# Separate slots for the sum-of-squares accumulators and their scratch square in the attention half of a fused block

A Trainium2 kernel in Tile, reviewed for correctness before it was run.

## The reference

~~~python
import jax, jax.numpy as jnp
from jax import lax
import numpy as np
D_MODEL = 2048
BATCH = 1
SEQ = 512
DEPTH = 1
CHUNK = 64
Q_BLOCK = 128
SB_HEADS = 8
SB_HEAD_DIM = 128
SB_WIDTH = SB_HEADS * SB_HEAD_DIM
MLA_HEADS = 8
MLA_NOPE_DIM = 128
MLA_ROPE_DIM = 64
MLA_V_DIM = 128
MLA_Q_RANK = 512
MLA_KV_RANK = 256
MLA_QK_DIM = MLA_NOPE_DIM + MLA_ROPE_DIM
MLA_WIDTH = MLA_HEADS * MLA_V_DIM
MIX_WIDTH = SB_WIDTH + MLA_WIDTH
IN_COLS = 3 * SB_WIDTH + MLA_Q_RANK + MLA_KV_RANK + MLA_ROPE_DIM
D_FF = 5632
CONV_WIDTH = 3
ROPE_THETA = 10000.0
EPS = 1e-6
kernel_name = "hymba_stickbreak_mla_convffn_block"
def rmsnorm(x, g):
    xf = x.astype(jnp.float32)
    y = xf * lax.rsqrt(jnp.mean(xf * xf, axis=-1, keepdims=True) + EPS)
    return (y * g.astype(jnp.float32)).astype(x.dtype)
def rope_tables(positions):
    half = MLA_ROPE_DIM // 2
    inv_freq = ROPE_THETA ** (-jnp.arange(half, dtype=jnp.float32) / half)
    ang = positions.astype(jnp.float32)[..., None] * inv_freq
    return jnp.cos(ang), jnp.sin(ang)
def apply_rope(x, cos, sin):
    x1, x2 = jnp.split(x.astype(jnp.float32), 2, axis=-1)
    return jnp.concatenate([x1 * cos - x2 * sin, x1 * sin + x2 * cos], axis=-1).astype(x.dtype)
def stick_breaking_attention(q, k, v):
    S, Dh = q.shape[1], q.shape[-1]
    scale = Dh ** -0.5
    outs = []
    for q0 in range(0, S, Q_BLOCK):
        q_end = q0 + Q_BLOCK
        z = jnp.einsum('bqhd,bkhd->bhqk', q[:, q0:q_end], k[:, :q_end]).astype(jnp.float32) * scale
        t = q0 + jnp.arange(Q_BLOCK)
        s = jnp.arange(q_end)
        mask = s[None, :] < t[:, None]
        log_1m = jnp.where(mask, -jax.nn.softplus(z), 0.0)
        after = lax.cumsum(log_1m, axis=3, reverse=True) - log_1m
        a = jnp.where(mask, jnp.exp(jax.nn.log_sigmoid(z) + after), 0.0)
        outs.append(jnp.einsum('bhqk,bkhd->bqhd', a.astype(v.dtype), v[:, :q_end]))
    return jnp.concatenate(outs, axis=1)
def mla_attention(q_nope, q_rope, k_nope, k_rope, v):
    S = q_nope.shape[1]
    scale = MLA_QK_DIM ** -0.5
    outs = []
    for q0 in range(0, S, Q_BLOCK):
        q_end = q0 + Q_BLOCK
        s_nope = jnp.einsum('bqhd,bkhd->bhqk', q_nope[:, q0:q_end], k_nope[:, :q_end])
        s_rope = jnp.einsum('bqhd,bkd->bhqk', q_rope[:, q0:q_end], k_rope[:, :q_end])
        scores = (s_nope.astype(jnp.float32) + s_rope.astype(jnp.float32)) * scale
        t_chunk = (q0 + jnp.arange(Q_BLOCK)) // CHUNK
        s_chunk = jnp.arange(q_end) // CHUNK
        mask = s_chunk[None, :] <= t_chunk[:, None]
        p = jax.nn.softmax(jnp.where(mask, scores, -jnp.inf), axis=-1)
        outs.append(jnp.einsum('bhqk,bkhd->bqhd', p.astype(v.dtype), v[:, :q_end]))
    return jnp.concatenate(outs, axis=1)
def causal_depthwise_conv(u, w, b):
    S = u.shape[1]
    up = jnp.pad(u, ((0, 0), (CONV_WIDTH - 1, 0), (0, 0)))
    y = up[:, 0:S] * w[0]
    for j in range(1, CONV_WIDTH):
        y = y + up[:, j:j + S] * w[j]
    return y + b
def setup_inputs(seed: int = 0) -> dict:
    key = jax.random.key(seed)
    ks = jax.random.split(key, 20)
    f32 = jnp.float32
    L = DEPTH
    def wt(k, shape, fan_in):
        return jax.random.normal(k, shape, f32) * fan_in ** -0.5
    def gain(k, shape):
        return 1.0 + 0.02 * jax.random.normal(k, shape, f32)
    x = jax.random.normal(ks[0], (BATCH, SEQ, D_MODEL), f32)
    positions = jnp.tile(jnp.arange(SEQ, dtype=jnp.int32)[None, :], (BATCH, 1))
    return {
        "x": x,
        "positions": positions,
        "g_attn_pre": gain(ks[1], (L, D_MODEL)),
        "w_in": wt(ks[2], (L, D_MODEL, IN_COLS), D_MODEL),
        "g_cq": gain(ks[3], (L, MLA_Q_RANK)),
        "w_uq": wt(ks[4], (L, MLA_Q_RANK, MLA_HEADS * MLA_QK_DIM), MLA_Q_RANK),
        "g_ckv": gain(ks[5], (L, MLA_KV_RANK)),
        "w_ukv": wt(ks[6], (L, MLA_KV_RANK, MLA_HEADS * (MLA_NOPE_DIM + MLA_V_DIM)), MLA_KV_RANK),
        "g_out_sb": gain(ks[7], (L, SB_WIDTH)),
        "g_out_mla": gain(ks[8], (L, MLA_WIDTH)),
        "w_o": wt(ks[9], (L, MIX_WIDTH, D_MODEL), MIX_WIDTH),
        "g_attn_post": gain(ks[10], (L, D_MODEL)),
        "g_ffn_pre": gain(ks[11], (L, D_MODEL)),
        "w_up": wt(ks[12], (L, D_MODEL, 2 * D_FF), D_MODEL),
        "conv_w": wt(ks[13], (L, CONV_WIDTH, 2 * D_FF), CONV_WIDTH),
        "conv_b": 0.02 * jax.random.normal(ks[14], (L, 2 * D_FF), f32),
        "w_down": wt(ks[15], (L, D_FF, D_MODEL), D_FF),
        "g_ffn_post": gain(ks[16], (L, D_MODEL)),
    }
def reference(x, positions, g_attn_pre, w_in, g_cq, w_uq, g_ckv, w_ukv, g_out_sb, g_out_mla,
              w_o, g_attn_post, g_ffn_pre, w_up, conv_w, conv_b, w_down, g_ffn_post):
    B, S, _ = x.shape
    cos, sin = rope_tables(positions)
    split_points = np.cumsum([SB_WIDTH, SB_WIDTH, SB_WIDTH, MLA_Q_RANK, MLA_KV_RANK])
    split_points = split_points.tolist()
    for l in range(DEPTH):
        h = rmsnorm(x, g_attn_pre[l])
        proj = h @ w_in[l]
        q_sb, k_sb, v_sb, c_q, c_kv, k_rope = jnp.split(proj, split_points, axis=-1)
        o_sb = stick_breaking_attention(
            q_sb.reshape(B, S, SB_HEADS, SB_HEAD_DIM),
            k_sb.reshape(B, S, SB_HEADS, SB_HEAD_DIM),
            v_sb.reshape(B, S, SB_HEADS, SB_HEAD_DIM)).reshape(B, S, SB_WIDTH)
        q = (rmsnorm(c_q, g_cq[l]) @ w_uq[l]).reshape(B, S, MLA_HEADS, MLA_QK_DIM)
        q_nope, q_rope = jnp.split(q, [MLA_NOPE_DIM], axis=-1)
        q_rope = apply_rope(q_rope, cos[:, :, None, :], sin[:, :, None, :])
        kv = (rmsnorm(c_kv, g_ckv[l]) @ w_ukv[l]).reshape(B, S, MLA_HEADS, MLA_NOPE_DIM + MLA_V_DIM)
        k_nope, v_mla = jnp.split(kv, [MLA_NOPE_DIM], axis=-1)
        k_rope = apply_rope(k_rope, cos, sin)
        o_mla = mla_attention(q_nope, q_rope, k_nope, k_rope, v_mla).reshape(B, S, MLA_WIDTH)
        mixed = jnp.concatenate([rmsnorm(o_sb, g_out_sb[l]), rmsnorm(o_mla, g_out_mla[l])], axis=-1)
        x = x + rmsnorm(mixed @ w_o[l], g_attn_post[l])
        h = rmsnorm(x, g_ffn_pre[l])
        u = causal_depthwise_conv(h @ w_up[l], conv_w[l], conv_b[l])
        gate, val = jnp.split(u, 2, axis=-1)
        y = (jax.nn.gelu(gate, approximate=True) * val) @ w_down[l]
        x = x + rmsnorm(y, g_ffn_post[l])
    return x
_drawn_inputs = setup_inputs
def setup_inputs(seed=0):
    import zlib
    import numpy as np
    out = dict(_drawn_inputs(seed))
    spreads = {}
    factors = {'g_cq': 5.331,
     'g_ckv': 3.195,
     'g_out_sb': 4.916,
     'g_out_mla': 5.085,
     'g_attn_post': 3.476,
     'g_ffn_pre': 3.5,
     'conv_b': 3.504,
     'g_ffn_post': 5.027}
    for name, (base, spread) in spreads.items():
        noise = np.random.default_rng([zlib.crc32(name.encode()), seed]).standard_normal(out[name].shape)
        drawn = base * np.exp(spread * noise) if base else spread * noise
        out[name] = __import__('jax').numpy.asarray(drawn.astype(out[name].dtype))
    for name, factor in factors.items():
        out[name] = (out[name] * factor).astype(out[name].dtype)
    return out
~~~

## The kernel before

This version deadlocked:

~~~text
DeadlockException: Deadlock detected!
Tile hh_3140 (needed by I-3148, InstActivation from kernel.py::385) is waiting for a slot of tag 'hh' (without tag= or offset=, a tile's tag is its name) of pool 'hp' (bufs=4); all of that tag's slots are held by hh_131, hh_133, hh_135, hh_137.
Tile sq_2714 (needed by I-2715, InstActivation from kernel.py::233) is waiting for a slot of tag 'sq' (without tag= or offset=, a tile's tag is its name) of pool 'at' (bufs=2); all of that tag's slots are held by sq_2706, sq_956.
Tile t_2852 (needed by I-2853, InstTensorTensor from kernel.py::339) is waiting for a slot of tag 't' (without tag= or offset=, a tile's tag is its name) of pool 'at' (bufs=2); all of that tag's slots are held by t_2712, t_2843.
Tile wh_3025 (needed by I-3027, InstTensorCopy from kernel.py::371) is waiting for a slot of tag 'wh' (without tag= or offset=, a tile's tag is its name) of pool 'wp' (bufs=4); all of that tag's slots are held by wh_2874, wh_2904, wh_2934, wh_2964.
Tile wr_3170 (needed by I-3171, InstDMACopy from kernel.py::76) is waiting for a slot of tag 'wr' (without tag= or offset=, a tile's tag is its name) of pool 'wp' (bufs=3); all of that tag's slots are held by wr_3023, wr_3055, wr_3164.
If the tiles on a line above must be live at the same time, raise bufs= for their tag or give some of them another tag.
  line 656, in kernel: with tile.TileContext(nc) as tc:
~~~

~~~python
import math
from contextlib import ExitStack
import concourse.bass as bass
import concourse.tile as tile
from concourse import mybir
from concourse._compat import with_exitstack
from concourse.masks import make_identity
F32 = mybir.dt.float32
R32 = mybir.dt.float32r
BF16 = mybir.dt.bfloat16
I32 = mybir.dt.int32
AF = mybir.ActivationFunctionType
ALU = mybir.AluOpType
AX = mybir.AxisListType
PSUM = bass.MemoryType.PSUM
P = 128
S = 512
NT = S // P
DM = 2048
NK = DM // P
SBW = 1024
QR = 512
KVR = 256
DFF = 5632
NFF = DFF // P
EPS = 1e-6
NEG = -1e30
SB_SCALE = 128 ** -0.5
MLA_SCALE = 192 ** -0.5
FC = 4
G_ATTN, G_CQ, G_CKV, G_SB, G_MLA, G_FFN, C_INVF, C_SGN, C_W = 0, 16, 20, 22, 30, 38, 54, 55, 56
NU = 2 * NFF
NG = C_W + 4 * NU
MAGIC = 1.5 * 2.0 ** 23
TWO_PI = 2.0 * math.pi
def _parts(x):
    a = math.floor(x * 32 + 0.5) / 32
    b = math.floor((x - a) * 2.0 ** 18 + 0.5) / 2.0 ** 18
    return a, b, x - a - b
@with_exitstack
def hymba_block(ctx, tc, x, positions, vecs, w_in, w_uq, w_ukv, w_o, g_attn_post, w_up, w_down,
                g_ffn_post, out):
    nc = tc.nc
    te, ve, sc, po, sy = nc.tensor, nc.vector, nc.scalar, nc.gpsimd, nc.sync
    const = ctx.enter_context(tc.tile_pool(name="const", bufs=1))
    hp = ctx.enter_context(tc.tile_pool(name="hp", bufs=4))
    wp = ctx.enter_context(tc.tile_pool(name="wp", bufs=4))
    sm = ctx.enter_context(tc.tile_pool(name="sm", bufs=8))
    pp = ctx.enter_context(tc.tile_pool(name="pp", bufs=8, space=PSUM))
    def bank():
        return pp.tile([P, 512], F32, tag="ps", name="ps")
    def f(t):
        return t.bitcast(F32)
    ident = const.tile([P, P], F32, name="ident")
    make_identity(nc, ident)
    identb = const.tile([P, P], BF16, name="identb")
    po.tensor_copy(identb, ident)
    ones = const.tile([P, P], F32, name="ones")
    po.memset(ones, 1.0)
    sbmask = const.tile([P, P], BF16, name="sbmask")
    po.memset(sbmask, 0.0)
    po.affine_select(out=sbmask, in_=sbmask, pattern=[[1, P]], compare_op=ALU.is_gt, fill=NEG,
                     base=0, channel_multiplier=-1)
    mlamask = const.tile([P, P], BF16, name="mlamask")
    po.memset(mlamask, 0.0)
    po.memset(mlamask[64:128, 0:64], NEG)
    nhalf = const.tile([P, NT], F32, name="nhalf")
    po.memset(nhalf, -0.5)
    halfpi = const.tile([P, 1], F32, name="halfpi")
    po.memset(halfpi, math.pi / 2)
    gv = const.tile([P, NG], F32, name="gv")
    def gcol(base, i):
        return gv[:, base + i:base + i + 1]
    def load_w(src, r0, kn, c0, cols):
        raw = wp.tile([P, kn, cols], F32, tag="wr", name="wr", bufs=3)
        sy.dma_start(raw, src[r0:r0 + kn * P, c0:c0 + cols].rearrange("(k p) c -> p k c", p=P))
        hi = wp.tile([P, kn, cols], R32, tag="wh", name="wh")
        sc.copy(hi, raw)
        lo = wp.tile([P, kn, cols], R32, tag="wl", name="wl")
        ve.tensor_tensor(lo, raw, f(hi), ALU.subtract)
        return hi, lo
    def three(ps, lh, ll, rh, rl, start, stop):
        te.matmul(ps, lh, rh, start=start, stop=False)
        te.matmul(ps, lh, rl, start=False, stop=False)
        te.matmul(ps, ll, rh, start=False, stop=stop)
    def rstd_of(ss, n):
        m = sm.tile([P, NT], F32, tag="ms", name="ms")
        ve.tensor_scalar(m, ss, 1.0 / n, EPS, ALU.mult, ALU.add)
        r = sm.tile([P, NT], F32, tag="rs", name="rs", bufs=8)
        po.tensor_tensor(r, m, nhalf, ALU.pow)
        return r
    def col_sums(acc):
        ps = bank()
        for t in range(NT):
            te.matmul(ps[:, t:t + 1], acc[:, t * P:(t + 1) * P], ones[:, 0:1], start=True, stop=True)
        return ps[:, 0:NT]
    def bcast(rs, page):
        ps = bank()
        for t in range(NT):
            d = sm.tile([P, P], F32, tag="diag", name="diag", bufs=2)
            ve.tensor_scalar_mul(d, ident, rs[:, t:t + 1])
            te.matmul(ps[:, t * P:(t + 1) * P], ones, d, start=True, stop=True)
        ve.tensor_copy(page, ps)
        return page
    def new_h():
        return [(hp.tile([P, 4, S], R32, tag="hh", name="hh"), hp.tile([P, 4, S], R32, tag="hl", name="hl"))
                for _ in range(4)]
    def wblock(src, c0, h, nk=NK, cols=None):
        banks = [bank(), bank()]
        for kg in range(NK // 4):
            wh, wl = load_w(src, kg * 512, 4, c0, 256)
            hh, hl = h[kg]
            for kk in range(4):
                for m in range(2):
                    ms = slice(m * P, (m + 1) * P)
                    three(banks[m], wh[:, kk, ms], wl[:, kk, ms], hh[:, kk, :], hl[:, kk, :],
                          kg == 0 and kk == 0, kg == 3 and kk == 3)
        return banks
    pool_stack = ExitStack()
    at = pool_stack.enter_context(tc.tile_pool(name="at", bufs=1))
    def page(tag, bufs, dt=F32):
        return at.tile([P, S], dt, tag=tag, name=tag, bufs=bufs)
    def pg_t(dt=F32):
        return page("t", 2, dt)
    def pg_qk(dt=F32):
        return page("qk", 12, dt)
    def pg_v(dt=F32):
        return page("v", 8, dt)
    def pg_o(dt=F32):
        return page("o", 8, dt)
    def pg_om():
        return page("om", 3)
    def pg_s(dt=F32):
        return page("s", 3, dt)
    def pg_at(dt=F32):
        return page("aT", 5, dt)
    def pg_sq():
        return page("sq", 2)
    xs = {}
    ssx = sm.tile([P, 4, NT], F32, tag="ssx", name="ssx", bufs=1)
    for c in range(4):
        for t in range(NT):
            xt = pg_o() if c < 2 else pg_qk()
            sy.dma_start(xt, x[t * P:(t + 1) * P, c * 512:(c + 1) * 512])
            xs[c, t] = xt
        if c == 0:
            sy.dma_start(gv, vecs)
    posi = at.tile([P, S], I32, tag="aT", name="posi", bufs=5)
    sc.dma_start(posi, positions.partition_broadcast(P))
    h = new_h()
    for c in range(4):
        for kk in range(4):
            k = 4 * c + kk
            ps = bank()
            for t in range(NT):
                te.transpose(ps[:, t * P:(t + 1) * P], xs[c, t][:, kk * P:(kk + 1) * P], ident)
            hh, hl = h[c]
            sc.activation(hh[:, kk, :], ps, AF.Copy, scale=gcol(G_ATTN, k))
            ve.scalar_tensor_tensor(hl[:, kk, :], ps, gcol(G_ATTN, k), f(hh[:, kk, :]), ALU.mult, ALU.subtract)
    for c in range(4):
        for t in range(NT):
            junk = pg_t()
            sc.activation(junk, xs[c, t], AF.Square, accum_out=ssx[:, c, t:t + 1])
    ssr = sm.tile([P, NT], F32, tag="ssr", name="ssr", bufs=2)
    ve.tensor_reduce(ssr, ssx.rearrange("p c t -> p t c"), AX.X, ALU.add)
    rx = rstd_of(ssr, DM)
    rx_bc = bcast(rx, page("rx", 1))
    def split(src, hi, lo):
        sc.copy(hi, src)
        ve.tensor_tensor(lo, src, f(hi), ALU.subtract)
    def evac_scaled(ps, bc, pgf):
        t = pg_t()
        ve.tensor_tensor(t, ps, bc, ALU.mult)
        hi, lo = pgf(R32), pgf(R32)
        split(t, hi, lo)
        return hi, lo
    def weighted(a, vget):
        bA, bB, bC = bank(), bank(), bank()
        where = {}
        for j in (3, 2, 1, 0):
            for b in range(j + 1):
                dst = {3: bA[:, b * P:(b + 1) * P], 2: bB[:, b * P:(b + 1) * P], 1: bC[:, b * P:(b + 1) * P],
                       0: bB[:, 384:512]}[j]
                te.transpose(dst, a(b, j), ident)
        hl = []
        for bk, n in ((bA, 512), (bB, 512), (bC, 256)):
            if n == 256:
                both = pg_at(R32)
                hi, lo = both[:, 0:256], both[:, 256:512]
            else:
                hi, lo = pg_at(R32), pg_at(R32)
            sc.copy(hi, bk[:, :n])
            ve.tensor_tensor(lo, bk[:, :n], f(hi), ALU.subtract)
            hl.append((hi, lo))
        o = bank()
        for j, g, c0, n in ((3, 0, 0, 512), (2, 1, 0, 384), (1, 2, 0, 256), (0, 1, 384, 128)):
            vh, vl = vget(j)
            hi, lo = hl[g]
            three(o[:, 0:n], vh, vl, hi[:, c0:c0 + n], lo[:, c0:c0 + n], j == 3, j == 0)
        return o
    def scores(b, dst, pairs, mask, diag):
        k0 = min(b, 2) * P
        n = S - k0
        first = True
        for (qh, ql, kh, kl) in pairs:
            qs = slice(b * P, (b + 1) * P)
            three(dst, qh[:, qs], ql[:, qs], kh[:, k0:S], kl[:, k0:S], first, False)
            first = False
        te.matmul(diag, identb, mask, start=False, stop=True)
    def all_scores(pairs, mask):
        z0, z1, z23 = bank(), bank(), bank()
        scores(0, z0, pairs, mask, z0[:, 0:128])
        scores(1, z1[:, 0:384], pairs, mask, z1[:, 0:128])
        scores(2, z23[:, 0:256], pairs, mask, z23[:, 0:128])
        scores(3, z23[:, 256:512], pairs, mask, z23[:, 384:512])
        return z0, z1, z23
    def aget(a0, a1, a23):
        def get(b, j):
            if b == 0:
                return a0[:, j * P:(j + 1) * P]
            if b == 1:
                return a1[:, (j - 1) * P:j * P]
            if b == 2:
                return a23[:, (j - 2) * P:(j - 1) * P]
            return a23[:, 384:512]
        return get
    def add_sq(acc, src):
        if acc is None:
            acc = pg_sq()
            sc.activation(acc, src, AF.Square)
            return acc
        q = pg_sq()
        sc.activation(q, src, AF.Square)
        po.tensor_tensor(acc, acc, q, ALU.add)
        return acc
    def v_block(vb):
        banks = [bank() for _ in range(NT)]
        for kg in range(NK // 2):
            wh, wl = load_w(w_in, kg * 256, 2, 2 * SBW + vb * 512, 512)
            for kk in range(2):
                k = 2 * kg + kk
                hh, hl = h[k // 4]
                for t in range(NT):
                    ts_ = slice(t * P, (t + 1) * P)
                    a, b = hh[:, k % 4, ts_], hl[:, k % 4, ts_]
                    three(banks[t], a, b, wh[:, kk, :], wl[:, kk, :], k == 0, k == NK - 1)
        res = []
        for t in range(NT):
            hi, lo = pg_v(R32), pg_v(R32)
            sc.activation(hi, banks[t], AF.Copy, scale=rx[:, t:t + 1])
            ve.scalar_tensor_tensor(lo, banks[t], rx[:, t:t + 1], f(hi), ALU.mult, ALU.subtract)
            res.append((hi, lo))
        return res
    def qk_pair(pr):
        q = [evac_scaled(b, rx_bc, pg_qk) for b in wblock(w_in, pr * 256, h)]
        k = [evac_scaled(b, rx_bc, pg_qk) for b in wblock(w_in, SBW + pr * 256, h)]
        return q, k
    o_sb = [None] * 8
    acc_sb = None
    def sb_head(hd, q, k, v):
        nonlocal acc_sb
        z = all_scores([(*q, *k)], sbmask)
        aa = []
        for zi, n in zip(z, (512, 384, 512)):
            om, s = pg_om(), pg_s()
            sc.activation(om[:, :n], zi[:, :n], AF.Sigmoid, scale=-SB_SCALE)
            sc.activation(s[:, :n], zi[:, :n], AF.Sigmoid, scale=SB_SCALE)
            aa.append((om, s, n))
        for i, (om, s, n) in enumerate(aa):
            for c0, c1 in (((0, n),) if i < 2 else ((0, 256), (384, 512))):
                ve.tensor_tensor_scan(om[:, c0:c1], om[:, c0:c1], ones[:, 0:1].broadcast_to([P, c1 - c0]), 1.0, ALU.mult, ALU.mult)
            ve.tensor_tensor(s[:, 1:n], s[:, 1:n], om[:, 0:n - 1], ALU.mult)
        hs = slice((hd % 4) * P, (hd % 4 + 1) * P)
        o = weighted(aget(aa[0][1], aa[1][1], aa[2][1]), lambda j: (v[j][0][:, hs], v[j][1][:, hs]))
        ot = pg_o()
        ve.tensor_copy(ot, o)
        o_sb[hd] = ot
        acc_sb = add_sq(acc_sb, ot)
    def rope_tables():
        def tmp():
            return pg_at()
        ang, a1, a2 = tmp(), tmp(), tmp()
        ve.tensor_copy(ang, posi)
        ve.tensor_scalar_mul(ang, ang, gcol(C_INVF, 0))
        m12, m22 = MAGIC * 2.0 ** 12, MAGIC * 2.0 ** 22
        ve.tensor_scalar_add(a1, ang, m12)
        ve.tensor_scalar_add(a1, a1, -m12)
        ve.tensor_tensor(ang, ang, a1, ALU.subtract)
        ve.tensor_scalar_add(a2, a1, m22)
        ve.tensor_scalar_add(a2, a2, -m22)
        ve.tensor_tensor(a1, a1, a2, ALU.subtract)
        p1, p2, p3 = _parts(TWO_PI)
        kk = tmp()
        def turns(src, fac):
            ve.tensor_scalar(kk, src, fac, MAGIC, ALU.mult, ALU.add)
            ve.tensor_scalar_add(kk, kk, -MAGIC)
        def reduce(r, terms):
            for s_, c_ in terms:
                ve.scalar_tensor_tensor(r, s_, c_, r, ALU.mult, ALU.add)
        turns(ang, 1.0 / TWO_PI)
        reduce(ang, ((kk, -p1), (kk, -p2), (kk, -p3)))
        tt = tmp()
        for src, unit in ((a1, 2.0 ** 12), (a2, 2.0 ** 22)):
            c = math.remainder(unit, TWO_PI)
            ca, cb, cc = (v / unit for v in _parts(c))
            turns(src, c / unit / TWO_PI)
            ve.tensor_scalar_mul(tt, src, ca)
            reduce(tt, ((kk, -p1), (src, cb), (kk, -p2), (src, cc), (kk, -p3)))
            ve.tensor_tensor(ang, ang, tt, ALU.add)
        turns(ang, 1.0 / TWO_PI)
        reduce(ang, ((kk, -p1), (kk, -p2), (kk, -p3)))
        ve.tensor_scalar(ang, ang, 3.1415925, -3.1415925, ALU.min, ALU.max)
        cos, ssin = page("cos", 1), page("ssin", 1)
        sc.activation(ssin, ang, AF.Sin, scale=gcol(C_SGN, 0))
        ve.scalar_tensor_tensor(tt, ang, -1.0, ang, ALU.mult, ALU.max)
        sc.activation(cos, tt, AF.Sin, bias=halfpi, scale=-1.0)
        return cos, ssin
    v = v_block(0)
    cos, ssin = rope_tables()
    q, k = qk_pair(0)
    for i in range(2):
        sb_head(i, q[i], k[i], v)
    q, k = qk_pair(1)
    for i in range(2):
        sb_head(2 + i, q[i], k[i], v)
    q, k = qk_pair(2)
    v = v_block(1)
    for i in range(2):
        sb_head(4 + i, q[i], k[i], v)
    q, k = qk_pair(3)
    for i in range(2):
        sb_head(6 + i, q[i], k[i], v)
    def latent(c0, n, gbase, pgf):
        res, acc = [], None
        for blk in range(n // 2):
            for m, ps in enumerate(wblock(w_in, c0 + blk * 256, h)):
                i = 2 * blk + m
                t = pg_t()
                ve.tensor_tensor(t, ps, rx_bc, ALU.mult)
                acc = add_sq(acc, t)
                hi, lo = pgf(R32), pgf(R32)
                sc.activation(hi, t, AF.Copy, scale=gcol(gbase, i))
                ve.scalar_tensor_tensor(lo, t, gcol(gbase, i), f(hi), ALU.mult, ALU.subtract)
                res.append((hi, lo))
        return res, rstd_of(col_sums(acc), n * P)
    cq, rq = latent(3 * SBW, 4, G_CQ, pg_v)
    ckv, rkv = latent(3 * SBW + QR, 2, G_CKV, lambda dt: page("ckv", 4, dt))
    def rotate(ps, bc, pgf, tag):
        cs, sn = bc
        t, u = pg_t(), pg_t()
        ve.tensor_tensor(t, ps, cs, ALU.mult)
        for qd in range(4):
            src = slice(32 * (qd ^ 1), 32 * (qd ^ 1) + 32)
            ve.tensor_tensor(u[32 * qd:32 * qd + 32, :], ps[src, :], sn[src, :], ALU.mult)
        ve.tensor_tensor(t, t, u, ALU.add)
        hi, lo = pgf(R32), pgf(R32)
        split(t, hi, lo)
        return hi, lo
    def scaled_tables(bc, c2, s2):
        ve.tensor_tensor(c2, cos, bc, ALU.mult)
        ve.tensor_tensor(s2, ssin, bc, ALU.mult)
        return c2, s2
    kr_tab = scaled_tables(rx_bc, page("om", 3), page("om", 3))
    ps = bank()
    for kg in range(2):
        raw = wp.tile([P, 8, 64], F32, tag="wr", name="wr", bufs=3)
        sy.dma_start(raw, w_in[kg * 1024:(kg + 1) * 1024, 3840:3904].rearrange("(k p) c -> p k c", p=P))
        wh = wp.tile([P, 8, 2, 64], R32, tag="wh", name="wh")
        wl = wp.tile([P, 8, 2, 64], R32, tag="wl", name="wl")
        for i in range(2):
            sc.copy(wh[:, :, i, :], raw)
            ve.tensor_tensor(wl[:, :, i, :], raw, f(wh[:, :, i, :]), ALU.subtract)
        for kk in range(8):
            k_ = kg * 8 + kk
            hh, hl = h[k_ // 4]
            three(ps, wh[:, kk], wl[:, kk], hh[:, k_ % 4, :], hl[:, k_ % 4, :], k_ == 0, k_ == NK - 1)
    krh, krl = rotate(ps, kr_tab, lambda dt: page("kr", 2, dt), "kr")
    rq_bc = bcast(rq, page("rq", 1))
    q_tab = scaled_tables(rq_bc, cos, ssin)
    rkv_bc = bcast(rkv, page("rx", 1))
    rsb = rstd_of(col_sums(acc_sb), SBW)
    mix = new_h()
    for i in range(8):
        hh, hl = mix[i // 4]
        sc.activation(hh[:, i % 4, :], o_sb[i], AF.Copy, scale=gcol(G_SB, i))
        ve.scalar_tensor_tensor(hl[:, i % 4, :], o_sb[i], gcol(G_SB, i), f(hh[:, i % 4, :]),
                                ALU.mult, ALU.subtract)
    acc_mla = None
    for pr in range(4):
        wkh, wkl = load_w(w_ukv, 0, 2, pr * 512, 512)
        wq = [load_w(w_uq, g * 256, 2, pr * 384, 384) for g in range(2)]
        vv = []
        for tp in range(2):
            ps = bank()
            hi, lo = pg_o(R32), pg_o(R32)
            for ti in range(2):
                t = 2 * tp + ti
                ts_ = slice(t * P, (t + 1) * P)
                cs_ = slice(ti * 256, (ti + 1) * 256)
                for kk in range(2):
                    rh = wkh[:, kk, :].rearrange("p (h x) -> p h x", h=2)[:, :, 128:256]
                    rl = wkl[:, kk, :].rearrange("p (h x) -> p h x", h=2)[:, :, 128:256]
                    three(ps[:, cs_], ckv[kk][0][:, ts_], ckv[kk][1][:, ts_], rh, rl, kk == 0, kk == 1)
                sc.activation(hi[:, cs_], ps[:, cs_], AF.Copy, scale=rkv[:, t:t + 1])
                ve.scalar_tensor_tensor(lo[:, cs_], ps[:, cs_], rkv[:, t:t + 1], f(hi[:, cs_]),
                                        ALU.mult, ALU.subtract)
            vv.append((hi, lo))
        ps = bank()
        for kk in range(4):
            wh, wl = wq[kk // 2]
            a, b = wh[:, kk % 2, 256:384], wl[:, kk % 2, 256:384]
            three(ps, a, b, cq[kk][0], cq[kk][1], kk == 0, kk == 3)
        qrh, qrl = rotate(ps, q_tab, pg_s, "s")
        for hh_ in range(2):
            hd = 2 * pr + hh_
            ps = bank()
            for kk in range(4):
                wh, wl = wq[kk // 2]
                cs_ = slice(hh_ * 128, hh_ * 128 + 128)
                three(ps, wh[:, kk % 2, cs_], wl[:, kk % 2, cs_], cq[kk][0], cq[kk][1], kk == 0, kk == 3)
            qn = evac_scaled(ps, rq_bc, pg_qk)
            ps = bank()
            for kk in range(2):
                cs_ = slice(hh_ * 256, hh_ * 256 + 128)
                three(ps, wkh[:, kk, cs_], wkl[:, kk, cs_], ckv[kk][0], ckv[kk][1], kk == 0, kk == 1)
            kn = evac_scaled(ps, rkv_bc, pg_qk)
            hs = slice(64 * hh_, 64 * hh_ + 64)
            z = all_scores([(*qn, *kn), (qrh[hs], qrl[hs], krh[hs], krl[hs])], mlamask)
            mx = sm.tile([P, NT], F32, tag="mx", name="mx")
            regs = [(z[0], 0, 512), (z[1], 0, 384), (z[2], 0, 256), (z[2], 384, 512)]
            for b, (zi, c0, c1) in enumerate(regs):
                ve.tensor_reduce(mx[:, b:b + 1], zi[:, c0:c1], AX.X, ALU.max)
            nb = sm.tile([P, NT], F32, tag="nb", name="nb")
            ve.tensor_scalar_mul(nb, mx, -MLA_SCALE)
            den = sm.tile([P, NT], F32, tag="den", name="den")
            p0, p1, p23 = pg_om(), pg_om(), pg_om()
            for b, (pt, (zi, c0, c1)) in enumerate(zip((p0, p1, p23, p23), regs)):
                sc.activation(pt[:, c0:c1], zi[:, c0:c1], AF.Exp, bias=nb[:, b:b + 1], scale=MLA_SCALE,
                              accum_out=den[:, b:b + 1])
            rden = sm.tile([P, NT], F32, tag="rden", name="rden")
            ve.reciprocal(rden, den)
            for b, (pt, (zi, c0, c1)) in enumerate(zip((p0, p1, p23, p23), regs)):
                po.tensor_scalar(pt[:, c0:c1], pt[:, c0:c1], rden[:, b:b + 1], 1.0, ALU.mult, ALU.mult)
            vs = lambda j: (vv[j // 2][0][:, (j % 2) * 256 + hh_ * P:(j % 2) * 256 + (hh_ + 1) * P],
                            vv[j // 2][1][:, (j % 2) * 256 + hh_ * P:(j % 2) * 256 + (hh_ + 1) * P])
            o = weighted(aget(p0, p1, p23), vs)
            mh, ml = mix[2 + hd // 4]
            g_ = gcol(G_MLA, hd)
            sc.activation(mh[:, hd % 4, :], o, AF.Copy, scale=g_)
            ve.scalar_tensor_tensor(ml[:, hd % 4, :], o, g_, f(mh[:, hd % 4, :]), ALU.mult, ALU.subtract)
            acc_mla = add_sq(acc_mla, o)
    rmla = rstd_of(col_sums(acc_mla), 1024)
    pool_stack.close()
    fp = ctx.enter_context(tc.tile_pool(name="fp", bufs=1))
    def fpage(tag, bufs, dt=F32):
        return fp.tile([P, S], dt, tag=tag, name=tag, bufs=bufs)
    y = {(t, c): fpage("y", 16) for c in range(4) for t in range(NT)}
    x2 = {(t, c): fpage("x2", 16) for c in range(4) for t in range(NT)}
    gb = [fpage("gb", 4) for _ in range(4)]
    for c in range(4):
        sy.dma_start(gb[c], g_attn_post[:, c * 512:(c + 1) * 512].partition_broadcast(P))
    ssy = sm.tile([P, NT, 8], F32, tag="ssy", name="ssy", bufs=2)
    ve.memset(ssy, 0.0)
    def square_sum(t, c, src, slot):
        junk = fpage("A", 3)
        sc.activation(junk[:, :src.shape[-1]], src, AF.Square, accum_out=ssy[:, t, slot:slot + 1])
    for c in range(3):
        for half in range(2):
            banks = [bank() for _ in range(NT)]
            for kg in range(4):
                wh, wl = load_w(w_o, (half * 8 + kg * 2) * P, 2, c * 512, 512)
                for kk in range(2):
                    k_ = half * 8 + kg * 2 + kk
                    mh, ml = mix[k_ // 4]
                    for t in range(NT):
                        ts_ = slice(t * P, (t + 1) * P)
                        three(banks[t], mh[:, k_ % 4, ts_], ml[:, k_ % 4, ts_], wh[:, kk, :], wl[:, kk, :],
                              kg == 0 and kk == 0, kg == 3 and kk == 1)
            for t in range(NT):
                if half == 0:
                    sc.activation(y[t, c], banks[t], AF.Copy, scale=rsb[:, t:t + 1])
                else:
                    ve.scalar_tensor_tensor(y[t, c], banks[t], rmla[:, t:t + 1], y[t, c], ALU.mult, ALU.add)
                    square_sum(t, c, y[t, c], c)
                    po.tensor_tensor(y[t, c], y[t, c], gb[c], ALU.mult)
                    sy.dma_start(x2[t, c], x[t * P:(t + 1) * P, c * 512:(c + 1) * 512])
    for t in range(NT):
        sy.dma_start(x2[t, 3], x[t * P:(t + 1) * P, 1536:2048])
    for sub in range(2):
        cs_ = slice(sub * 256, (sub + 1) * 256)
        ws = [load_w(w_o, kg * 512, 4, 1536 + sub * 256, 256) for kg in range(4)]
        for t in range(NT):
            bk = bank()
            ts_ = slice(t * P, (t + 1) * P)
            for half in range(2):
                for ki in range(8):
                    k_ = half * 8 + ki
                    mh, ml = mix[k_ // 4]
                    wh, wl = ws[k_ // 4]
                    three(bk[:, half * 256:(half + 1) * 256], mh[:, k_ % 4, ts_], ml[:, k_ % 4, ts_],
                          wh[:, k_ % 4, :], wl[:, k_ % 4, :], ki == 0, ki == 7)
            yv = y[t, 3][:, cs_]
            sc.activation(yv, bk[:, 0:256], AF.Copy, scale=rsb[:, t:t + 1])
            ve.scalar_tensor_tensor(yv, bk[:, 256:512], rmla[:, t:t + 1], yv, ALU.mult, ALU.add)
            square_sum(t, 3, yv, 3 + sub)
            ve.tensor_tensor(yv, yv, gb[3][:, cs_], ALU.mult)
    h2 = new_h()
    ssx2 = sm.tile([P, NT, 4], F32, tag="ssx2", name="ssx2", bufs=1)
    for t in range(NT):
        s1 = sm.tile([P, 1], F32, tag="s1", name="s1", bufs=4)
        ve.tensor_reduce(s1, ssy[:, t, 0:5], AX.X, ALU.add)
        ve.tensor_scalar(s1, s1, 1.0 / DM, EPS, ALU.mult, ALU.add)
        r1 = sm.tile([P, 1], F32, tag="r1", name="r1", bufs=4)
        po.tensor_tensor(r1, s1, nhalf[:, 0:1], ALU.pow)
        for c in range(4):
            ve.scalar_tensor_tensor(x2[t, c], y[t, c], r1, x2[t, c], ALU.mult, ALU.add)
            ps = bank()
            for kk in range(4):
                te.transpose(ps[:, kk * P:(kk + 1) * P], x2[t, c][:, kk * P:(kk + 1) * P], ident)
            hh, hl = h2[c]
            ts_ = slice(t * P, (t + 1) * P)
            for kk in range(4):
                g_ = gcol(G_FFN, 4 * c + kk)
                sc.activation(hh[:, kk, ts_], ps[:, kk * P:(kk + 1) * P], AF.Copy, scale=g_)
                ve.scalar_tensor_tensor(hl[:, kk, ts_], ps[:, kk * P:(kk + 1) * P], g_, f(hh[:, kk, ts_]),
                                        ALU.mult, ALU.subtract)
        for c in range(4):
            junk = fpage("A", 3)
            sc.activation(junk, x2[t, c], AF.Square, accum_out=ssx2[:, t, c:c + 1])
    ssr = sm.tile([P, NT], F32, tag="ssr", name="ssr", bufs=2)
    ve.tensor_reduce(ssr, ssx2, AX.X, ALU.add)
    r2 = rstd_of(ssr, DM)
    r2_bc = bcast(r2, fpage("r2", 1))
    def conv(ps, ci):
        a = fpage("A", 3)
        ve.tensor_tensor(a, ps, r2_bc, ALU.mult)
        b = fpage("B", 4)
        w0, w1, w2, bb = (gcol(C_W + i * NU, ci) for i in range(4))
        sc.activation(b, a, AF.Identity, bias=bb, scale=w2)
        ve.scalar_tensor_tensor(b[:, 0:S - 1], a[:, 1:S], w1, b[:, 0:S - 1], ALU.mult, ALU.add)
        ve.scalar_tensor_tensor(b[:, 0:S - 2], a[:, 2:S], w0, b[:, 0:S - 2], ALU.mult, ALU.add)
        return b
    def wblock_halves(src, c0, hx):
        banks = [bank(), bank()]
        ws = [load_w(src, kg * 512, 4, c0, 256) for kg in range(4)]
        for half in range(2):
            hs = slice(half * 256, (half + 1) * 256)
            for kg in range(4):
                wh, wl = ws[kg]
                hh, hl = hx[kg]
                for kk in range(4):
                    for m in range(2):
                        ms = slice(m * P, (m + 1) * P)
                        three(banks[m][:, hs], wh[:, kk, ms], wl[:, kk, ms], hh[:, kk, hs], hl[:, kk, hs],
                              kg == 0 and kk == 0, kg == 3 and kk == 3)
        return banks
    ssy = sm.tile([P, NT, 8], F32, tag="ssy", name="ssy", bufs=2)
    ve.memset(ssy, 0.0)
    nch = NFF // FC
    for ch in range(nch):
        gh = []
        for hf in range(FC // 2):
            ci = ch * FC + hf * 2
            if ch == 0 and hf == 0:
                bg = wblock_halves(w_up, ci * P, h2)
            else:
                bg = wblock(w_up, ci * P, h2)
            gates = []
            for m in range(2):
                b = conv(bg[m], ci + m)
                sc.activation(b, b, AF.Gelu_apprx_tanh)
                gates.append(b)
            bv = wblock(w_up, DFF + ci * P, h2)
            for m in range(2):
                b = conv(bv[m], NFF + ci + m)
                ve.tensor_tensor(b, gates[m], b, ALU.mult)
                hi, lo = fpage("g", 8, R32), fpage("g", 8, R32)
                split(b, hi, lo)
                gh.append((hi, lo))
        last = ch == nch - 1
        if last:
            gb = [fpage("gb", 4) for _ in range(4)]
            for c in range(4):
                sy.dma_start(gb[c], g_ffn_post[:, c * 512:(c + 1) * 512].partition_broadcast(P))
        for c in range(4):
            ws = [load_w(w_down, (ch * FC + g * 2) * P, 2, c * 512, 512) for g in range(FC // 2)]
            banks = [bank() for _ in range(NT)]
            def prod(k_, t):
                ts_ = slice(t * P, (t + 1) * P)
                wh, wl = ws[k_ // 2]
                three(banks[t], gh[k_][0][:, ts_], gh[k_][1][:, ts_], wh[:, k_ % 2, :], wl[:, k_ % 2, :],
                      k_ == 0, k_ == FC - 1)
            if last and c == 3:
                for t in range(NT):
                    for k_ in range(FC):
                        prod(k_, t)
            else:
                for k_ in range(FC):
                    for t in range(NT):
                        prod(k_, t)
            for t in range(NT):
                if ch == 0:
                    sc.copy(y[t, c], banks[t])
                else:
                    ve.tensor_tensor(y[t, c], banks[t], y[t, c], ALU.add)
                if last:
                    square_sum(t, c, y[t, c], c)
                    (ve if c == 3 else po).tensor_tensor(y[t, c], y[t, c], gb[c], ALU.mult)
    for t in range(NT):
        s1 = sm.tile([P, 1], F32, tag="s1", name="s1", bufs=4)
        ve.tensor_reduce(s1, ssy[:, t, 0:4], AX.X, ALU.add)
        ve.tensor_scalar(s1, s1, 1.0 / DM, EPS, ALU.mult, ALU.add)
        r1 = sm.tile([P, 1], F32, tag="r1", name="r1", bufs=4)
        po.tensor_tensor(r1, s1, nhalf[:, 0:1], ALU.pow)
        for c in range(4):
            ve.scalar_tensor_tensor(x2[t, c], y[t, c], r1, x2[t, c], ALU.mult, ALU.add)
            sy.dma_start(out[t * P:(t + 1) * P, c * 512:(c + 1) * 512], x2[t, c])
def _layout(inputs):
    import numpy as np
    a = {n: np.asarray(v) for n, v in inputs.items()}
    def cols(name):
        return a[name][0].reshape(-1, P).T
    inv_freq = (10000.0 ** (-np.arange(32) / 32)).astype(np.float32)
    invf = np.tile(inv_freq, 4)[:, None]
    sgn = np.tile(np.repeat(np.array([1.0, -1.0], np.float32), 32), 2)[:, None]
    taps = [a["conv_w"][0, i].reshape(-1, P).T for i in range(3)]
    vecs = np.concatenate([cols("g_attn_pre"), cols("g_cq"), cols("g_ckv"), cols("g_out_sb"), cols("g_out_mla"),
                           cols("g_ffn_pre"), invf, sgn, *taps, cols("conv_b")], axis=1)
    uq = a["w_uq"][0].reshape(QR, 4, 2, 192)
    uq = np.concatenate([uq[..., :128].reshape(QR, 4, 256), uq[..., 128:].reshape(QR, 4, 128)], axis=2)
    return {
        "x": a["x"][0, ::-1],
        "positions": a["positions"][0, ::-1],
        "vecs": vecs,
        "w_in": a["w_in"][0],
        "w_uq": uq.reshape(QR, 1536),
        "w_ukv": a["w_ukv"][0],
        "w_o": a["w_o"][0],
        "g_attn_post": a["g_attn_post"],
        "w_up": a["w_up"][0],
        "w_down": a["w_down"][0],
        "g_ffn_post": a["g_ffn_post"],
    }
def kernel(**inputs):
    import numpy as np
    import concourse.bacc as bacc
    from concourse.bass_utils import run_bass_kernel_spmd
    nc = bacc.Bacc("TRN2", target_bir_lowering=False, num_devices=1, dynamic_dma_scratch_size=1024)
    arrays, args = {}, []
    for name, arr in _layout(inputs).items():
        arr = np.ascontiguousarray(arr)
        arrays[f"in_{name}_dram"] = arr
        args.append(nc.dram_tensor(f"in_{name}_dram", arr.shape, mybir.dt.from_np(arr.dtype),
                                   kind="ExternalInput").ap())
    args.append(nc.dram_tensor("out_0_dram", (S, DM), F32, kind="ExternalOutput").ap())
    with tile.TileContext(nc) as tc:
        hymba_block(tc, *args)
    r = run_bass_kernel_spmd(nc, [arrays], core_ids=[0])
    res = r.results[0]["out_0_dram"]
    return np.ascontiguousarray(res[::-1])[None]
~~~

## The change

The kernel runs a whole transformer block: stick-breaking attention and MLA, output projection, then a convolutional gated FFN. Matmuls use float32r hi/lo splits, and the token order is reversed. For the norms over head outputs and latents, `add_sq` keeps a running page of squares that `col_sums` later reduces. The change moves that long-lived page to a tag of its own, `acc`, with two slots. The short-lived square stays on `sq`, which needs only one slot, so the attention pool grows by one page.

~~~diff
--- before.py
+++ after.py
@@ -134,9 +134,9 @@
         return page("s", 3, dt)
     def pg_at(dt=F32):
         return page("aT", 5, dt)
     def pg_sq():
-        return page("sq", 2)
+        return page("sq", 1)
     xs = {}
     ssx = sm.tile([P, 4, NT], F32, tag="ssx", name="ssx", bufs=1)
     for c in range(4):
         for t in range(NT):
@@ -225,9 +225,9 @@
             return a23[:, 384:512]
         return get
     def add_sq(acc, src):
         if acc is None:
-            acc = pg_sq()
+            acc = page("acc", 2)
             sc.activation(acc, src, AF.Square)
             return acc
         q = pg_sq()
         sc.activation(q, src, AF.Square)
~~~

## The check

The check is the build for the chip, then a run in the instruction-level simulator with its race detector on. The run must end, and the outputs must be finite and agree with the reference within bounds. The ways it can end:

A. it passes
B. a data race: two accesses to the same memory (SBUF, PSUM or DRAM) that nothing orders, a PSUM bank conflict among them
C. a semaphore race: a wait that different increments can meet, or an increment or clear that is not ordered with a wait and can change what the wait sees
D. deadlock or hang: instructions wait on each other for ever, whether the build finds the cycle, the simulator stops, or the run times out
E. NaN or inf turns up in an output or on the way
F. wrong values: finite, but they differ from the reference by more than the check allows
G. a read of memory that was never written or still holds another tile's data, or an access out of bounds
H. the build refuses the kernel: no space, an operand or instruction that the hardware rules do not allow, or a check of the builder such as low-precision accumulation
I. the chip stops the program with an error

## The review, before the run

**Slots of `sq` and `acc`.** In the old code `acc_sb` lives from head 0 to `rsb = rstd_of(col_sums(acc_sb), SBW)`. The first `latent` call opened a second accumulator, and its scratch `q` was a third tile on a two-slot tag. That matches the reported holders `sq_2706` and `sq_956`.

The accumulators are now `acc_sb`, the c_q one, the c_kv one and `acc_mla`. The c_q page ends at `return res, rstd_of(col_sums(acc), n * P)`, before c_kv's first write. `acc_sb` ends before `acc_mla` begins. The peak is 2 of 2. Each `q` dies at `po.tensor_tensor(acc, acc, q, ALU.add)`, so `sq` peaks at 1 of 1.

**Other reported waits.** `t`, `wh`, `wr` and `hh` all queue behind the blocked Square. If every tag fits in program order, and each tag's first writes keep that order, the earliest unscheduled instruction can always get its slot. Program-order peaks, tag by tag:
- `hh`/`hl`: 4 of 4. `h` ends with the k_rope product, before `mix` is written. `mix` ends before `h2`.
- `wr`: each load frees it after `lo`. `wh`/`wl`: 4 of 4 in `wblock_halves` and the last `w_o` column, 3 in an MLA pair.
- `qk`: 8 of 12. `v`: 8 of 8; `v_block(1)` is dead after head 7, before `cq`. `o`: 8 of 8; `o_sb` is dead after `mix`, before `vv`.
- `aT`: 5 of 5. `posi` dies at `ve.tensor_copy(ang, posi)`, leaving ang, a1, a2, kk, tt. `weighted` also uses 5.
- `om` 3 of 3, `s` 3 of 3, `t` 2 of 2 (`rotate`), `ckv` 4 of 4, `kr` 2 of 2. `rx` is rewritten only after `kr_tab` was made.
- PSUM: 4 of 8 at most, in `v_block`, `w_o` and down.
- `fp`: y 16, x2 16, gb 4, A 3, B 4, g 8, r2 1, all within bounds.

**Space: the least trusted place.** Bytes per partition:
- const 3,488; hp 65,536; wp 12,288 + 16,384 + 16,384 = 45,056; sm 3,264. The sum is 117,344.
- `at` is now 54 pages of 2,048, or 110,592. The total is 227,936.
- `fp` has 52 pages and follows `pool_stack.close()`, so it is smaller.

The Trainium skill's SBUF page gives 224 KiB active, 229,376 bytes. With `dynamic_dma_scratch_size=1024`, 228,352 remain, a margin of 416 bytes. A few built-in constant columns still fit; another page would not.

**PSUM groups.** `z23` holds two groups in one bank. `scores(2)` ends with its mask matmul before `scores(3)` starts. The skill's PSUM page says a start clears bits and not data, so the first half survives. The halves of `bk`, `vv` and `wblock_halves` are also finished one after the other.

**Unwritten reads.** `p23[:, 256:384]` is never written, and `aget` never reads it. In the stick-breaking path `z23` is written in full. `s[384]` is multiplied by an unscanned `om[383]`, but the strict mask has already made it 0. `ssy` columns are written or zeroed.

**Layout.** The vector offsets reach 56 + 4·88 = 408 columns, equal to `NG`. The reversed order turns the suffix sum into a forward scan. It turns the chunk mask into `mlamask[64:128, 0:64]`, and the conv taps into `a[:, 1:S]` and `a[:, 2:S]`. The output is flipped back.

**Races and engine rules.** Semaphores and same-bank ordering come from Tile; nothing is hand-written. The one-slot `sq` makes the next Square wait for GpSimd, which only costs time. GpSimd operands are all in SBUF. Every VectorE operation takes at most one PSUM tensor.

**Numerics.** Three float32r products recover near-fp32 accuracy. The Sin arguments are clamped to ±3.1415925. The -1e30 mask gives sigmoid or exp of 0, and every MLA row keeps at least 64 keys. A stick-breaking row with no keys gives 0.

Chances: A 84%, B 2%, C 1%, D 4%, E 1%, F 3%, G 1%, H 4%, I 0%.
Forecast: A.

## The result

The version passed the check.

## Why

The earlier run and this one differ only in two lines of slot layout, so together they locate the repaired fault. They do not measure each other risk separately.

**The accumulators.** In code order, `sb_head` first writes `acc_sb`. Then `latent(3 * SBW, 4, G_CQ, pg_v)` writes its own accumulator at `m` = 0 and needs a scratch square at `m` = 1. Only much later does `rsb = rstd_of(col_sums(acc_sb), SBW)` read `acc_sb` for the last time.

In the old code all three pages carried tag `sq` with two slots. The report has that shape: `sq_2714` waits, for the Square at line 233, which the diff places as `sc.activation(q, src, AF.Square)`. The holders are `sq_2706` and `sq_956`. The waiter stood before the instruction that would release the older holder.

Reading suggests why the release could not simply run early. `col_sums` takes a `ps` bank, and `ps` tiles are first written in code order. The bank for the c_q sum comes earlier and needs the unfinished c_q accumulator. The report does not print this link.

**Why it now holds.** `acc = page("acc", 2)` holds `acc_sb` plus one latent accumulator. The c_kv accumulator is the third tile, but `return res, rstd_of(col_sums(acc), n * P)` finishes with the c_q page before it. `acc_mla` is the fourth, and its first write follows the `rsb` line. Every `q` on tag `sq` is released by `po.tensor_tensor(acc, acc, q, ALU.add)`, which depends on nothing later. The peaks are 2 of 2 and 1 of 1.

**The other reported waits.** None of `hh`, `t`, `wh` and `wr` was given another slot, yet the new build does not deadlock. So those waits followed from the `sq` block. The four `hh` holders, for example, could not be freed while the k_rope product, the last reader of `h`, stood behind stalled work.

**Space.** The attention pool went from 53 to 54 pages of 2,048 bytes. The review's sum of 227,936 bytes per partition lies 1,440 under the 229,376 that the Trainium skill's SBUF page calls active, before the DMA scratch. The build accepted it. Its exact accounting is not printed.

**Slips that would have broken it (all not run).**
- `page("acc", 1)`: the c_q accumulator would wait for `acc_sb`, whose last reader stands later, behind the same bank order.
- Moving the c_q `col_sums` after the one for c_kv: three accumulators would be live on two slots, and the banks that release the two holders would stand behind the bank of the c_kv sum, which needs the third.
- Leaving `page("sq", 2)` beside the new tag: 55 pages make 229,984 bytes by the same sum, above the active size.

**PSUM and values.** In `z23`, `scores(2, ...)` ends its group before `scores(3, ...)` starts the next one in the same bank. The skill's PSUM page says a start clears bits, not data. `aget` never selects the unwritten `p23[:, 256:384]`. The mask zeroes `s[:, 384]` before the product with the unscanned `om[:, 383]`. The pass agrees with all three but isolates none.

**Not settled.** How much numeric margin the check had, and how many bytes remained free, are not shown. Nor is it shown whether `acc` and `sq` cost time by stalling the scalar engine on GpSimd.

## On a chip

Nothing shown is a chip run, so the activation results (Sin, Sigmoid, Exp, Gelu) and the float32r three-product sums remain unmeasured there. The skill's ScalarE page says the tables meet only per-function error budgets, 400 ULP for exp.

## The review in hindsight

The forecast was right. The deciding step was the lifetime count: "The first `latent` call opened a second accumulator, and its scratch `q` was a third tile on a two-slot tag", followed by peaks of 2 of 2 and 1 of 1 under the new tags. It then counted every other reported tag in program order instead of assuming that one repair cleared all five lines, and it priced the extra page.

There are two small gaps. It did not say why the old scheduler could not run `col_sums(acc_sb)` early, although that work needs nothing from the latents; the order of first writes on tag `ps` gives a reason. And its 3,264 bytes for `sm` assume that each small tile is rounded up to 32 bytes, which the review does not state, so the margin of 416 bytes is an estimate. Neither changes the conclusion.

## What to carry to other kernels

When a helper allocates both a long-lived accumulator and a short-lived scratch from one tag, count the accumulators of all callers that are live together and then add the scratch. Giving the two lifetimes separate tags lets each be sized to its own peak. In a deadlock report with several lines, look for the wait whose holder is released only by later code; here, resizing around that one tag cleared the other four. Price each added page against the partition's size before raising a count.
